# A change to a kernel

A Trainium2 kernel in raw Bass. Each change is traced through the code before it is run; then its result is given, and at the end why.

## The inputs

From the reference program:

~~~python
D_MODEL = 1024
BATCH = 1
SEQ = 512
DEPTH = 2
DEC_BATCH = 1
DEC_SEQ = 2048
PAST_LEN = 128
H_A = 6
HEAD_A = 64
A_W = H_A * HEAD_A
LORA_W = 64
LORA_A = 64
DECAY_SCALE = math.exp(-0.5)
H_B = 6
D_NOPE = 64
D_ROPE = 32
D_QK = D_NOPE + D_ROPE
D_V = 64
B_W = H_B * D_V
Q_RANK = 192
KV_RANK = 128
ROPE_THETA = 10000.0
Q_BLOCK = 128
C_GROUPS = 4
C_W = 256
C_GW = C_W // C_GROUPS
CHUNK = 128
D_MIX = A_W + B_W + C_W
CONV_W = 3
A_CONV_COLS = 3 * A_W + 2 * LORA_W + 2 * LORA_A
IN_COLS = A_CONV_COLS + A_W + Q_RANK + KV_RANK + D_ROPE + B_W + 3 * C_W
NORM_EPS = 1e-6
GN_EPS = 64e-5
kernel_name = "hybrid_rwkv7_mla_gmlp_encoder"
_drawn_inputs = setup_inputs
def setup_inputs(seed: int = 0) -> dict:
    key = jax.random.key(seed)
    ks = jax.random.split(key, 32)
    n = lambda i, shape: jax.random.normal(ks[i], shape, jnp.float32)
    D = D_MODEL
    conv_base = jnp.array([0.25, 1.0, 0.25], jnp.float32)[None, :, None]
    return {
        'x_prompt': n(0, (BATCH, SEQ, D)),
        'x_sample': n(1, (DEC_BATCH, DEC_SEQ, D)),
        'c_prompt': n(2, (BATCH, D)),
        'c_sample': n(3, (DEC_BATCH, D)),
        'norm_w': 1.0 + 0.02 * n(4, (DEPTH, D)),
        'ada_w': n(5, (DEPTH, D, 3 * D)) * (0.5 * D ** -0.5),
        'ada_b': 0.1 * n(6, (DEPTH, 3 * D)),
        'w_in': n(7, (DEPTH, D, IN_COLS)) * D ** -0.5,
        'conv_a': conv_base + 0.1 * n(8, (DEPTH, CONV_W, A_CONV_COLS)),
        'decay_w0': 0.5 * n(9, (DEPTH, 2, A_W)),
        'decay_up': n(10, (DEPTH, 2, LORA_W, A_W)) * (0.5 * LORA_W ** -0.5),
        'iclr_a0': 0.5 * n(11, (DEPTH, 2, A_W)),
        'iclr_up': n(12, (DEPTH, 2, LORA_A, A_W)) * (0.5 * LORA_A ** -0.5),
        'k_k': 0.85 + 0.05 * n(13, (DEPTH, A_W)),
        'k_a': 1.0 + 0.05 * n(14, (DEPTH, A_W)),
        'r_k': 0.1 * n(15, (DEPTH, H_A, HEAD_A)),
        'gn_w': 1.0 + 0.02 * n(16, (DEPTH, A_W)),
        'gn_b': 0.02 * n(17, (DEPTH, A_W)),
        'q_norm_w': 1.0 + 0.02 * n(18, (DEPTH, Q_RANK)),
        'w_uq': n(19, (DEPTH, Q_RANK, H_B * D_QK)) * Q_RANK ** -0.5,
        'kv_norm_w': 1.0 + 0.02 * n(20, (DEPTH, KV_RANK)),
        'w_ukv': n(21, (DEPTH, KV_RANK, H_B * (D_NOPE + D_V))) * KV_RANK ** -0.5,
        'qk_q_norm_w': 1.0 + 0.02 * n(22, (DEPTH, D_QK)),
        'qk_k_norm_w': 1.0 + 0.02 * n(23, (DEPTH, D_QK)),
        'sgu_ln_w': 1.0 + 0.02 * n(24, (DEPTH, C_W)),
        'sgu_ln_b': 0.02 * n(25, (DEPTH, C_W)),
        'w_s': n(26, (DEPTH, C_GROUPS, CHUNK, CHUNK)) * (0.5 * CHUNK ** -0.5),
        'b_s': 1.0 + 0.1 * n(27, (DEPTH, C_GROUPS, CHUNK)),
        'w_out': n(28, (DEPTH, D_MIX, D)) * D_MIX ** -0.5,
    }
def setup_inputs(seed=0):
    import zlib
    import numpy as np
    out = dict(_drawn_inputs(seed))
    spreads = {}
    factors = {'norm_w': 3.784,
     'decay_up': 3.206,
     'k_k': 200.0,
     'k_a': 3.819,
     'gn_w': 187.608,
     'gn_b': 190.743,
     'q_norm_w': 26.461,
     'w_uq': 3.477,
     'kv_norm_w': 29.683,
     'qk_q_norm_w': 29.965,
     'qk_k_norm_w': 27.729,
     'sgu_ln_w': 52.528,
     'sgu_ln_b': 48.112,
     'b_s': 12.842}
    for name, (base, spread) in spreads.items():
        noise = np.random.default_rng([zlib.crc32(name.encode()), seed]).standard_normal(out[name].shape)
        drawn = base * np.exp(spread * noise) if base else spread * noise
        out[name] = __import__('jax').numpy.asarray(drawn.astype(out[name].dtype))
    for name, factor in factors.items():
        out[name] = (out[name] * factor).astype(out[name].dtype)
    return out
~~~

## The kernel

This version passes the check below. Parts that the changes do not touch are left out, as marked.

~~~python
import itertools
import math
from contextlib import ExitStack, contextmanager
import numpy as np
import concourse.bass as bass
from concourse import mybir
F32 = mybir.dt.float32
ALU = mybir.AluOpType
ACT = mybir.ActivationFunctionType
AX = mybir.AxisListType
P = 128
D = 1024
KD = D // P
T0, T1 = 512, 2048
T = T0 + T1
G = 512
NG = T // G
TPG = G // P
NT = T // P
LAYERS = 2
HA, DH = 6, 64
BA = HA * DH // P
CH = 64
NCONV = 11
NFB = NCONV + BA
WF = NFB * P
DECAY = math.exp(-0.5)
HB, DQK, DN, DR, DV = 6, 96, 64, 32, 64
QR, KVR = 192, 128
CW, CG, CGW = 256, 4, 64
Z_CQ, Z_CKV, Z_KR, Z_GB, Z_U, Z_V, Z_GC, WT = 0, 192, 320, 352, 736, 992, 1248, 1504
LEVELS = (2, 4, 8, 16, 32)
C_NORM, C_ADAB, C_CONV, C_W0, C_A0, C_KK, C_KA, C_RK, C_GNW, C_GNB, C_QN, C_KVN, C_BS, C_ALL = np.cumsum(
    [0, 8, 16, 33, 6, 6, 3, 3, 3, 3, 3, 2, 1, 4]).tolist()
R_GATE, R_QKW, R_LNW, R_LNB, R_ALL = np.cumsum([0, 1024, 12 * DQK, CW, CW]).tolist()
# ... lines 36 to 55 stand in the diff
def stage(nc, names):
    with ExitStack() as ctx:
        sems = [ctx.enter_context(nc.semaphore(f"{n}_{next(STAGES)}")) for n in names.split()]
        with nc.Block() as block:
            yield (block, *sems)
        for s in sems:
            nc.sync.sem_clear(s)
        nc.all_engine_barrier()
class Chain:
    def __init__(self, eng, sem):
        self.eng, self.sem, self.n = eng, sem, 0
# ... lines 67 to 70 left out
    def wait(self, n=None):
        self.eng.wait_ge(self.sem, self.n if n is None else n)
def build(nc, d):
    ctx = ExitStack()
    with ctx:
        def sb(name, shape, c=ctx):
            return c.enter_context(nc.sbuf_tensor(name, shape, F32))
        ps = ctx.enter_context(nc.psum_tensor("ps", [P, 8, 512], F32))
        kc = sb("kc", [P, K_ALL])
        col = sb("col", [P, C_ALL])
        amod = sb("amod", [P, NG, 2, KD])
        eps = sb("eps", [P, 4])
        ident = kc[:, K_ID:K_ID + P]
        sems = dict(nc=nc, d=d, ps=ps, kc=kc, col=col, amod=amod, eps=eps, ident=ident)
        zero = sb("zero", [P, NFB, 2])
        with stage(nc, "copied loaded constant") as (block, copied, loaded, setd):
            @block.sync
            def _(sp):
                sp.dma_start(kc[:, :], d["consts"]).then_inc(loaded, 16)
                sp.dma_start(d["xs"], d["x"]).then_inc(copied, 16)
                sp.wait_ge(loaded, 16)
                sp.wait_ge(setd, 3)
                for c in (0, T + 2):
                    sp.dma_start(d["zf"].rearrange("(m p) t -> p m t", p=P)[:, :, c:c + 2], zero[:, :, :]).then_inc(copied, 16)
                sp.wait_ge(copied, 48)
            @block.vector
            def _(v):
                v.memset(zero[:, :, :], 0.0).then_inc(setd, 1)
                v.memset(eps[:, 0:3], -0.5).then_inc(setd, 1)
# ... lines 100 to 107 stand in the diff
            out_projection(l, **sems)
        with stage(nc, "copied") as (block, copied):
            @block.sync
            def _(sp):
                sp.dma_start(d["out"], d["xs"]).then_inc(copied, 16)
                sp.wait_ge(copied, 16)
def modulation(l, nc, d, ps, kc, col, amod, eps, ident):
    with ExitStack() as ctx:
        ada = ctx.enter_context(nc.sbuf_tensor("mod_ada", [P, KD, 3 * D], F32))
        ct = ctx.enter_context(nc.sbuf_tensor("mod_ct", [P, KD, 2], F32))
# ... lines 118 to 121 left out
        with stage(nc, "arrived silu modulated gates sent chain") as (
                block, arrived, silu, modulated, gates, sent, chain):
            @block.sync
            def _(sp):
                sp.dma_start(ct[:, :, :], d["c"]).then_inc(arrived, 16)
                sp.dma_start(col[:, :], d["cols"][bass.ds(l * P, P), :]).then_inc(arrived, 16)
                sp.dma_start(gb[:, :], d["rows"][bass.ds(l, 1), R_GATE:R_GATE + D].to_broadcast([2, D])).then_inc(arrived, 16)
                for h in range(2):
                    sp.dma_start(ada[:, 4 * h:4 * h + 4, :],
                                 d["ada_w"][:, bass.ds(l * KD + 4 * h, 4), :]).then_inc(arrived, 16)
                sp.wait_ge(gates, 2)
                for g in range(NG):
                    s = min(g, 1)
                    sp.dma_start(d["gate"][g:g + 1, :], gr[s:s + 1, :]).then_inc(sent, 16)
                sp.wait_ge(sent, 16 * NG)
            @block.scalar
            def _(a):
                a.wait_ge(arrived, 16 * 5)
                a.activation(sg[:, :, :], ct[:, :, :], ACT.Silu).then_inc(silu, 1)
            @block.tensor
            def _(pe):
# ... lines 143 to 147 left out
                last.then_inc(modulated, 1)
# ... lines 149 to 153 left out
                last.then_inc(modulated, 1)
            @block.vector
            def _(v):
                ch = Chain(v, chain)
                v.wait_ge(modulated, 1)
                v.wait_ge(arrived, 16 * 5)
                ch.link(v.tensor_tensor(mc[:, :, :], ps[:, 0, 0:32].rearrange("p (m s) -> p m s", s=2),
                                        col[:, C_ADAB:C_ADAB + 16].unsqueeze(2).to_broadcast([P, 16, 2]), ALU.add))
                ch.wait()
                for g in range(NG):
                    s = min(g, 1)
                    v.tensor_copy(amod[:, g, 1, :], mc[:, 0:8, s])
                    v.scalar_tensor_tensor(amod[:, g, 0, :], mc[:, 8:16, s], 1.0, col[:, C_NORM:C_NORM + 8],
                                           ALU.add, ALU.mult)
                v.wait_ge(modulated, 2)
# ... lines 169 to 278 stand in the diff
        dup = sb("dup", [P, 2, BA * P])
        halo = sb("halo", [P, 2])
        km = sb("km", [P, BA])
        rkb = sb("rkb", [P, BA, P])
        kk = sb("kk", [P, BA, G])
        tmp = sb("tmp", [P, BA, G])
        sg = sb("sg", [P, BA, G])
# ... lines 286 to 294 stand in the diff
            uses.add(("bonus", m), "dve")
        for e in range(2):
            for m in range(BA):
                uses.add(("w", e, m), "act")
            for m in range(BA):
                uses.add(("a", e, m), "act")
        with stage(nc, "up chain") as (block, up, chain):
            @block.sync
# ... lines 303 to 309 stand in the diff
                for m in range(BA):
# ... lines 311 to 352 stand in the diff
                            a.wait_ge(filled, uses.ready(("w", e, m)))
                            a.activation(sg[:, m, :], ps[:, uses.bank(("w", e, m)), :], ACT.Sigmoid,
                                         bias=col[:, C_W0 + e * BA + m:C_W0 + e * BA + m + 1]).then_inc(act_out, 1)
                        for m in range(BA):
# ... lines 357 to 390 stand in the diff
                    v.tensor_copy(halo[:, :], kc[:, K_HALO:K_HALO + 2 * NG].rearrange("p (g s) -> p g s", s=2)[:, bass.ds(g, 1), :].rearrange("p g s -> p (g s)")).then_inc(chain, 1)
                    ch.n += 1
                    v.wait_ge(z_in, 32)
                    ch.wait()
                    v.tensor_scalar(zc[:, :, 0:1], zc[:, :, 0:1], halo[:, 0:1], None, ALU.mult).then_inc(first, 1)
                    v.tensor_scalar(zc[:, :, G + 1:G + 2], zc[:, :, G + 1:G + 2], halo[:, 1:2], None, ALU.mult).then_inc(first, 1)
                    order = (9, 10, 3, 4, 5, 0, 1, 2, 6, 7, 8)
                    for n, m in enumerate(order):
                        v.wait_ge(first, 3 + n)
                        ch.link(v.scalar_tensor_tensor(cv[:, m, :], zc[:, m, 1:G + 1], col[:, C_CONV + NCONV + m:C_CONV + NCONV + m + 1],
                                                       cv[:, m, :], ALU.mult, ALU.add))
                        ch.wait()
                        v.scalar_tensor_tensor(cv[:, m, :], zc[:, m, 2:G + 2],
                                               col[:, C_CONV + 2 * NCONV + m:C_CONV + 2 * NCONV + m + 1],
                                               cv[:, m, :], ALU.mult, ALU.add).then_inc(conv, 1)
                    v.wait_ge(conv, 11)
                    r, k, val = cv[:, 0:3, :], cv[:, 3:6, :], cv[:, 6:9, :]
                    for m in range(BA):
                        last = v.tensor_scalar(kk[:, m, :], cv[:, 3 + m, :], col[:, C_KK + m:C_KK + m + 1], None, ALU.mult)
                        ch.link(last)
                    ch.wait()
                    v.tensor_tensor(zc[:, 3:6, 0:G], r, k, ALU.mult).then_inc(keys, 1)
# ... lines 413 to 431 stand in the diff
                            if e:
                                o, i = ip[:, m, ::-1], sg[:, m, ::-1]
                            last = v.tensor_tensor_scan(o, rst, i, 0.0, ALU.mult, ALU.add)
                        last.then_inc(decayed, 1)
# ... lines 436 to 441 stand in the diff
                        end = CH if e == 0 else 0
                        ch.link(v.tensor_copy(pe_[:, :, :], pw[:, :, :, end:end + 1].rearrange("p m c t -> p m (c t)")))
                        v.wait_ge(act_out, uses.emptied(("a", e, BA - 1))[1])
                        ch.link(v.tensor_tensor(tmp[:, :, :], aa[:, :, :], kk[:, :, :], ALU.mult))
                        ch.wait()
                        v.wait_ge(inverse, 2 + 2 * e)
                        ch.link(v.tensor_tensor(sc[:, :, 2, :], tmp[:, :, :], ip[:, :, :], ALU.mult))
                        for m in range(BA):
                            ch.link(v.tensor_scalar(aa[:, m, :], aa[:, m, :], col[:, C_KA + m:C_KA + m + 1], km[:, m:m + 1], ALU.mult, ALU.add))
# ... lines 451 to 453 left out
                        v.tensor_tensor(sc[:, :, 3, :], aa[:, :, :], ip[:, :, :], ALU.mult).then_inc(scaled_out, 1)
                        if e == 0:
                            v.wait_ge(gated, 1)
# ... lines 457 to 459 left out
                            last.then_inc(gated, 1)
def rwkv_scan(l, nc, d, ps, kc, col, amod, eps, ident):
    HD = HA // 2
    with ExitStack() as ctx:
        def sb(name, shape):
            return ctx.enter_context(nc.sbuf_tensor("scan_" + name, shape, F32))
# ... lines 466 to 482 left out
        uses = Uses()
# ... lines 484 to 518 left out
            def _(v):
                for e in range(2):
                    for c in range(2):
                        v.memset(S[e][c][:, :, :], 0.0).then_inc(zeroed, 1)
        with nc.Fori(0, NT) as i:
            with stage(nc, "in0 in1 filled act_out dve_out inverse0 pend_m masked kept sent chain") as (
                    block, in0, in1, filled, act_out, dve_out, inverse0, pend_m, masked, kept, sent, chain):
                arrived = (in0, in1)
                emptied = {"act": act_out, "dve": dve_out}
                tile = lambda e: i if e == 0 else NT - 1 - i
                def wait_for(eng, label):
                    name, n = uses.emptied(label)
                    eng.wait_ge(emptied[name], n)
                @block.sync
                def _(sp):
                    for e in range(2):
                        for m in range(BA):
                            sp.dma_start(src[e][:, m, :, :], d["sc"][(e * BA + m) * P:(e * BA + m + 1) * P, :, bass.ds(tile(e) * P, P)]).then_inc(arrived[e], 16)
                        sp.dma_start(vf[e][:, :, :], d["sv"][:, bass.ds(tile(e) * P, P)].rearrange("(m p) t -> p m t", p=P)).then_inc(arrived[e], 16)
                        sp.dma_start(pend[e][:, :, :], d["pe"][e * BA * P:(e + 1) * BA * P, bass.ds(tile(e) * 2, 2)].rearrange("(m p) t -> p m t", p=P)).then_inc(arrived[e], 16)
                    for e in range(2):
                        wait_for(sp, ("O", e))
                        sp.dma_start(d["oa"][bass.ds(tile(e) * P + e * T, P), :], out[e][:, :]).then_inc(sent, 16)
                    sp.wait_ge(sent, 32)
# ... lines 543 to 754 left out
def mla_prepare(l, nc, d, ps, kc, col, amod, eps, ident):
    NH2 = 2 * HB
    with ExitStack() as ctx:
        def sb(name, shape):
            return ctx.enter_context(nc.sbuf_tensor("mla_" + name, shape, F32))
# ... lines 760 to 764 left out
        ss = sb("ss", [P, 2, TPG, 2])
        cT = [sb(f"cT{j}", [P, 3, P]) for j in range(TPG)]
        qk = [sb(f"qk{j}", [P, NH2, DQK]) for j in range(TPG)]
        sq = [sb(f"sq{j}", [P, NH2, DQK]) for j in range(TPG)]
# ... lines 769 to 772 left out
        uses = Uses()
# ... lines 774 to 783 left out
            def _(sp):
                sp.dma_start(wuq[:, :, :], d["w_uq"][:, bass.ds(l * 2, 2), :]).then_inc(loaded, 16)
                sp.dma_start(wkv[:, :], d["w_ukv"][bass.ds(l * P, P), :]).then_inc(loaded, 16)
                sp.dma_start(wn[:, :, :].rearrange("p h f -> p (h f)"),
                             d["rows"][bass.ds(l, 1), R_QKW:R_QKW + NH2 * DQK].to_broadcast([P, NH2 * DQK])).then_inc(loaded, 16)
                sp.wait_ge(loaded, 48)
            @block.vector
            def _(v):
                for j in range(TPG):
                    v.memset(cT[j][:, :, :], 0.0).then_inc(zeroed, 1)
                    v.memset(va[j][:, :, :], 1.0).then_inc(zeroed, 1)
        with nc.Fori(0, NG) as g:
            with stage(nc, "z_in sq rs scaled filled act_out dve_out ropek squared summed rsn chain rotated sent") as (
                    block, z_in, sqd, rs, scaled, filled, act_out, dve_out, ropek, squared, summed, rsn, chain, rotated, sent):
                emptied = {"act": act_out, "dve": dve_out}
# ... lines 799 to 802 left out
                def _(sp):
                    sp.dma_start(zb[:, :, :], d["zt"][bass.ds(g * G, G), 0:Z_GB].rearrange("(j p) n -> p j n", p=P)).then_inc(z_in, 16)
                    sp.dma_start(rope[:, :, :], d["rope"][bass.ds(g * G, G), :].rearrange("(j p) n -> p j n", p=P)).then_inc(z_in, 16)
                    for j in range(TPG):
                        wait_for(sp, ("qkv", j, 3))
                        sp.dma_start(d["va"][bass.ds(g * G + j * P, P), :], va[j][:, :, :].rearrange("p h c -> p (h c)")).then_inc(sent, 16)
                    for j in range(TPG):
                        wait_for(sp, ("t", j, 0))
                        wait_for(sp, ("t", j, 2))
                        sp.dma_start(d["qkt"].rearrange("(h f) t -> f h t", f=DQK)[:, :, bass.ds(g * G + j * P, P)], qT[j][:, :, :]).then_inc(sent, 16)
                    sp.wait_ge(sent, 16 * 2 * TPG)
                @block.scalar
                def _(a):
                    a.wait_ge(z_in, 32)
                    for j in range(TPG):
                        squares = sq[j][:, :, :].rearrange("p h f -> p (h f)")
# ... lines 819 to 921 left out
def mla_attention(l, nc, d, ps, kc, col, amod, eps, ident):
    NS, NPB, LAG = 4, 4, 2
    seqs = [(0, T0), (T0, T1)]
    with ExitStack() as ctx:
        def sb(name, shape):
            return ctx.enter_context(nc.sbuf_tensor("att_" + name, shape, F32))
# ... lines 928 to 936 left out
        uses = Uses()
        rows = []
        for first, n in seqs:
# ... lines 940 to 950 left out
            def _(v):
                v.memset(K[DQK:DQK + 1, :], 1.0).then_inc(ones, 1)
        with nc.Fori(0, HB) as h:
            with stage(nc, "arrived filled act_out dve_out maxed scores exps values o_out turned rec_s normed sent") as (
                    block, arrived, filled, act_out, dve_out, maxed, scores, exps, values, o_out, turned, rec_s, normed, sent):
                emptied = {"act": act_out, "dve": dve_out}
                @block.sync
                def _(sp):
                    sp.dma_start(Q[0:DQK, :], d["qkt"][bass.ds(h * DQK, DQK), :]).then_inc(arrived, 16)
                    sp.dma_start(K[0:DQK, :], d["qkt"][bass.ds(h * DQK + HB * DQK, DQK), :]).then_inc(arrived, 16)
                    sp.dma_start(V[:, :, :], d["va"].rearrange("(n p) c -> p n c", p=P)[:, :, bass.ds(h * (DV + 1), DV + 1)]).then_inc(arrived, 16)
                    sp.wait_ge(normed, NG)
                    sp.dma_start(d["ob"].rearrange("(n p) c -> p n c", p=P)[:, :, bass.ds(h * DV, DV)], out[:, :, :]).then_inc(sent, 16)
                    sp.wait_ge(sent, 16)
                @block.tensor
                def _(pe):
# ... lines 967 to 988 left out
                    for n in range(len(blocks) + LAG):
# ... lines 990 to 994 left out
                        if n >= LAG:
                            g, kb = blocks[n - LAG]
                            pe.wait_ge(exps, n - LAG + 1)
                            first = n - LAG == 0 or blocks[n - LAG - 1][0] != g
# ... lines 999 to 1006 left out
                def _(a):
                    for g in range(NG):
                        u = ("row", g)
                        a.wait_ge(filled, uses.ready(u))
                        a.activation(Q[DQK:DQK + 1, g * G:(g + 1) * G], ps[DQK:DQK + 1, uses.bank(u), :], ACT.Copy, scale=-1.0).then_inc(act_out, 1)
                    for n in range(len(blocks)):
                        a.wait_ge(scores, n + 1)
                        if n >= NPB:
                            a.wait_ge(values, n - NPB + 1)
                        a.activation(pr[:, n % NPB, :], ps[:, n % NS, :], ACT.Exp, scale=DQK ** -0.5).then_inc(exps, 1)
                @block.vector
                def _(v):
                    for t, c, k0 in rows:
                        u = ("m", t, c)
                        v.wait_ge(filled, uses.ready(u))
                        dst = mx[:, t:t + 1] if t < T0 // P else part[:, t, c:c + 1]
# ... lines 1023 to 1039 left out
def out_projection(l, nc, d, ps, kc, col, amod, eps, ident):
# ... lines 1041 to 1043 left out
    with ExitStack() as ctx:
        def sb(name, shape):
            return ctx.enter_context(nc.sbuf_tensor("fin_" + name, shape, F32))
# ... lines 1047 to 1049 left out
        gate = sb("gate", [P, D])
        gn = sb("gn", [P, BA, G])
        bn = sb("bn", [P, BA, G])
# ... lines 1053 to 1059 left out
        st = sb("st", [P, TPG, 8])
        sm = sb("sm", [P, TPG, 3, HA])
        rv = sb("rv", [P, 2, TPG])
        uses = Uses()
# ... lines 1064 to 1074 left out
            def _(sp):
                sp.dma_start(wo[:, :, :], d["w_out"][:, bass.ds(l * KD, KD), :]).then_inc(loaded, 16)
                sp.dma_start(ws[:, :, :], d["w_s"][bass.ds(l * P, P), :].rearrange("p (g n) -> p g n", g=CG)).then_inc(loaded, 16)
                sp.dma_start(ln[:, :, :].rearrange("p a n -> p (a n)"), d["rows"][bass.ds(l, 1), R_LNW:R_LNW + 2 * CW].to_broadcast([P, 2 * CW])).then_inc(loaded, 16)
                sp.wait_ge(loaded, 48)
        with nc.Fori(0, NG) as g:
            with stage(nc, "in0 in1 in2 in3 gates silu yb_s filled act_out dve_out stats rsv lnd yc_s mean cent squared vars rsn ya_s chain sent") as (
# ... lines 1082 to 1084 left out
                emptied = {"act": act_out, "dve": dve_out}
# ... lines 1086 to 1131 left out
                def _(v):
# ... lines 1133 to 1179 left out
                    for j in R4:
                        for c in range(2):
                            u = ("p", j, c)
                            w = slice(512 * c, 512 * (c + 1))
                            v.wait_ge(filled, uses.ready(u))
                            v.tensor_tensor(tmp[:, c, 0:512], ps[:, uses.bank(u), :], gate[:, w], ALU.mult).then_inc(dve_out, 1)
# ... lines 1186 to 1188 left out
                def _(pe):
                    def bank_free(u):
                        f = uses.former(u)
                        if f:
                            pe.wait_ge(emptied[f[0]], f[1])
# ... lines 1194 to 1223 left out
def shape_constants():
# ... lines 1225 to 1229 left out
    first = (a // 2 == b // 2)
# ... lines 1231 to 1252 left out
def kernel(**i):
# ... lines 1254 to 1263 left out
    col = np.concatenate([cols(a["norm_w"]), cols(a["ada_b"][:, 0:2 * D]), cols(a["conv_a"]), cols(a["decay_w0"]),
# ... lines 1265 to 1269 left out
    arrays = {
        "x": np.concatenate([a["x_prompt"][0], a["x_sample"][0]], axis=0),
        "c": np.stack([a["c_prompt"][0], a["c_sample"][0]]).reshape(2, KD, P).transpose(2, 1, 0),
        "consts": consts, "rope": rope, "cols": col.reshape(L * P, C_ALL), "rows": rows,
        "ada_w": a["ada_w"].reshape(L * KD, P, 3 * D), "w_f": w_f.reshape(L * KD, P, WF),
        "w_t": a["w_in"][:, :, WF:].reshape(L * KD, P, WT), "w_out": a["w_out"].reshape(L * KD, P, D),
# ... lines 1276 to 1278 left out
    }
    arrays = {n: np.ascontiguousarray(v) for n, v in arrays.items()}
    nc = _bacc.Bacc("TRN2", target_bir_lowering=False, num_devices=1)
# ... lines 1282 to 1288 stand in the diff
        d[n] = nc.dram_tensor("s_" + n, shape, F32, kind="Internal").ap()
    d["out"] = nc.dram_tensor("out", (T, D), F32, kind="ExternalOutput").ap()
    build(nc, d)
    r = _run(nc, [{"in_" + n: v for n, v in arrays.items()}], core_ids=[0])
    y = r.results[0]["out"]
    return y[None, 0:T0], y[None, T0:]
~~~

## The check

Each version is built for the chip and then run in the instruction-level simulator with its race detector on. The run must end, and the outputs must be finite and agree with the reference within bounds. A version can fail by a data race, a semaphore race, a deadlock, NaN or inf, wrong values, a read of memory that it has not written, or a refusal by the build. The simulator fills memory that was never written with NaN and refuses most reads of bytes that still belong to an earlier tile.

## Change 1, to the kernel above

~~~diff
--- before.py
+++ after.py
@@ -36,20 +36,20 @@
 K_ID, K_BD, K_MA, K_MX, K_MXT, K_LV, K_RST, K_KEEP, K_HALO, K_ALL = np.cumsum(
     [0, 128, 128, 1024, 256, 256, 640, 512, 40, 10]).tolist()
 class Uses:
-    def __init__(self):
-        self.order, self.at, self.n = [], {}, {"act": 0, "dve": 0}
+    def __init__(self, banks=8, base=0):
+        self.order, self.at, self.n, self.banks, self.base = [], {}, {"act": 0, "dve": 0}, banks, base
     def add(self, label, engine):
         self.n[engine] += 1
         self.at[label] = len(self.order)
         self.order.append((engine, self.n[engine]))
     def bank(self, label):
-        return self.at[label] % 8
+        return self.base + self.at[label] % self.banks
     def ready(self, label):
         return self.at[label] + 1
     def emptied(self, label):
         return self.order[self.at[label]]
     def former(self, label):
-        n = self.at[label] - 8
+        n = self.at[label] - self.banks
         return self.order[n] if n >= 0 else None
 STAGES = itertools.count()
 @contextmanager
@@ -100,8 +100,8 @@
                 v.memset(eps[:, 3:4], 1.0).then_inc(setd, 1)
         with nc.Fori(0, LAYERS) as l:
             modulation(l, **sems)
-            in_projection(l, **sems)
-            rwkv_prepare(l, **sems)
+            feature_projection(l, **sems)
+            token_projection(l, **sems)
             rwkv_scan(l, **sems)
             mla_prepare(l, **sems)
             mla_attention(l, **sems)
@@ -169,110 +169,102 @@
                 for j in range(2):
                     v.tensor_tensor(gr[:, 512 * j:512 * (j + 1)], ps[0:2, 1 + j, :],
                                     gb[:, 512 * j:512 * (j + 1)], ALU.add).then_inc(gates, 1)
-def in_projection(l, nc, d, ps, kc, col, amod, eps, ident):
+def feature_projection(l, nc, d, ps, kc, col, amod, eps, ident):
     with ExitStack() as ctx:
-        wf = ctx.enter_context(nc.sbuf_tensor("proj_wf", [P, KD, WF], F32))
-        wt = ctx.enter_context(nc.sbuf_tensor("proj_wt", [P, KD, WT], F32))
-        xt = ctx.enter_context(nc.sbuf_tensor("proj_xt", [P, TPG, D], F32))
-        hT = ctx.enter_context(nc.sbuf_tensor("proj_hT", [P, KD, G], F32))
+        def sb(name, shape):
+            return ctx.enter_context(nc.sbuf_tensor("feat_" + name, shape, F32))
         NB = 6
-        st = ctx.enter_context(nc.sbuf_tensor("proj_st", [P, NB, 512], F32))
-        cur = ctx.enter_context(nc.sbuf_tensor("proj_cur", [P, 2, KD], F32))
-        ss = ctx.enter_context(nc.sbuf_tensor("proj_ss", [P, 3, TPG], F32))
+        wf = sb("wf", [P, KD, WF])
+        x = sb("x", [P, TPG, D])
+        hT = sb("hT", [P, KD, G])
+        st = sb("st", [P, NB, G])
+        cur = sb("cur", [P, 2, KD])
+        ss = sb("ss", [P, 3, TPG])
         with stage(nc, "weights") as (block, weights):
             @block.sync
             def _(sp):
                 sp.dma_start(wf[:, :, :], d["w_f"][:, bass.ds(l * KD, KD), :]).then_inc(weights, 16)
-                sp.wait_ge(weights, 32)
-            @block.scalar
-            def _(a):
-                a.dma_start(wt[:, :, :], d["w_t"][:, bass.ds(l * KD, KD), :]).then_inc(weights, 16)
+                sp.wait_ge(weights, 16)
         uses = Uses()
         for k in range(KD):
             uses.add(("h", k), "dve")
-        outs = [("f", m, 0, G) for m in range(NFB)]
-        outs += [("t", j, c, min(c + 512, WT)) for j in range(TPG) for c in range(0, WT, 512)]
-        for n, o in enumerate(outs):
-            uses.add(o, "act" if n % 2 else "dve")
+        for m in range(NFB):
+            uses.add(("f", m), "act" if m % 2 else "dve")
         with nc.Fori(0, NG) as g:
-            with stage(nc, "x_in sq rs scaled filled act_out dve_out modv s0 s1 s2 s3 s4 s5") as (
-                    block, x_in, sq, rs, scaled, filled, act_out, dve_out, modv, *sent):
+            with stage(nc, "x_in square_sums roots scaled filled act_out dve_out modulated kept s0 s1 s2 s3 s4 s5") as (
+                    block, x_in, square_sums, roots, scaled, filled, act_out, dve_out, modulated, kept, *sent):
                 out_of = {"act": act_out, "dve": dve_out}
                 @block.sync
                 def _(sp):
-                    sp.dma_start(xt[:, :, :], d["xs"][bass.ds(g * G, G), :].rearrange("(j p) n -> p j n", p=P)).then_inc(x_in, 16)
-                    for n, o in enumerate(outs):
-                        eng, c = uses.emptied(o)
+                    sp.dma_start(x[:, :, :], d["xs"][bass.ds(g * G, G), :].rearrange("(j p) n -> p j n", p=P)).then_inc(x_in, 16)
+                    sp.wait_ge(dve_out, KD)
+                    sp.dma_start(d["ht"][:, bass.ds(g * G, G)].rearrange("(k p) t -> p k t", p=P), hT[:, :, :]).then_inc(kept, 16)
+                    for m in range(NFB):
+                        eng, c = uses.emptied(("f", m))
                         sp.wait_ge(out_of[eng], c)
-                        kind, m, a, b = o
-                        dst = (d["zf"][m * P:(m + 1) * P, bass.ds(g * G + 2, G)] if kind == "f"
-                               else d["zt"][bass.ds(g * G + m * P, P), a:b])
-                        sp.dma_start(dst, st[:, n % NB, 0:b - a]).then_inc(sent[n % NB], 16)
+                        sp.dma_start(d["zf"][m * P:(m + 1) * P, bass.ds(g * G + 2, G)], st[:, m % NB, :]).then_inc(sent[m % NB], 16)
+                    sp.wait_ge(kept, 16)
                     for i in range(NB):
-                        sp.wait_ge(sent[i], 16 * len(range(i, len(outs), NB)))
+                        sp.wait_ge(sent[i], 16 * len(range(i, NFB, NB)))
                 @block.scalar
                 def _(a):
                     a.wait_ge(x_in, 16)
                     for j in range(TPG):
-                        a.activation(hT[:, 2 * j:2 * j + 2, :], xt[:, j, :].rearrange("p (a n) -> p a n", a=2), ACT.Square,
-                                     accum_out=ss[:, 0, j:j + 1]).then_inc(sq, 1)
-                    for n, o in enumerate(outs):
-                        if uses.emptied(o)[0] == "act":
-                            if n >= NB:
-                                a.wait_ge(sent[n % NB], 16 * (n // NB))
-                            a.wait_ge(filled, uses.ready(o))
-                            w = o[3] - o[2]
-                            a.activation(st[:, n % NB, 0:w], ps[:, uses.bank(o), 0:w], ACT.Copy).then_inc(act_out, 1)
+                        a.activation(hT[:, 2 * j:2 * j + 2, :], x[:, j, :].rearrange("p (a n) -> p a n", a=2), ACT.Square,
+                                     accum_out=ss[:, 0, j:j + 1]).then_inc(square_sums, 1)
+                    for m in range(1, NFB, 2):
+                        if m >= NB:
+                            a.wait_ge(sent[m % NB], 16 * (m // NB))
+                        a.wait_ge(filled, uses.ready(("f", m)))
+                        a.activation(st[:, m % NB, :], ps[:, uses.bank(("f", m)), :], ACT.Copy).then_inc(act_out, 1)
                 @block.gpsimd
                 def _(p):
-                    p.wait_ge(sq, TPG)
-                    p.tensor_scalar(ss[:, 1, :], ss[:, 0, :], 1.0 / D, 1e-6, ALU.mult, ALU.add).then_inc(rs, 1)
-                    p.wait_ge(rs, 1)
-                    p.tensor_tensor(ss[:, 2, :], ss[:, 1, :], eps[:, 0:1].to_broadcast([P, TPG]), ALU.pow).then_inc(rs, 1)
+                    p.wait_ge(square_sums, TPG)
+                    p.tensor_scalar(ss[:, 1, :], ss[:, 0, :], 1.0 / D, 1e-6, ALU.mult, ALU.add).then_inc(roots, 1)
+                    p.wait_ge(roots, 1)
+                    p.tensor_tensor(ss[:, 2, :], ss[:, 1, :], eps[:, 0:1].to_broadcast([P, TPG]), ALU.pow).then_inc(roots, 1)
                 @block.vector
                 def _(v):
-                    v.tensor_copy(cur[:, :, :], amod[:, bass.ds(g, 1), :, :].rearrange("p g a k -> p (g a) k")).then_inc(modv, 1)
-                    v.wait_ge(rs, 2)
-                    for j in range(TPG):
-                        v.tensor_scalar(xt[:, j, :], xt[:, j, :], ss[:, 2, j:j + 1], None, ALU.mult).then_inc(scaled, 1)
-                    v.wait_ge(modv, 1)
+                    v.tensor_copy(cur[:, :, :], amod[:, bass.ds(g, 1), :, :].rearrange("p g a k -> p (g a) k")).then_inc(modulated, 1)
+                    v.wait_ge(roots, 2)
+                    for j in range(TPG):
+                        v.tensor_scalar(x[:, j, :], x[:, j, :], ss[:, 2, j:j + 1], None, ALU.mult).then_inc(scaled, 1)
+                    v.wait_ge(modulated, 1)
                     for k in range(KD):
                         v.wait_ge(filled, uses.ready(("h", k)))
                         v.tensor_scalar(hT[:, k, :], ps[:, uses.bank(("h", k)), :], cur[:, 0, k:k + 1],
                                         cur[:, 1, k:k + 1], ALU.mult, ALU.add).then_inc(dve_out, 1)
-                    for n, o in enumerate(outs):
-                        if uses.emptied(o)[0] == "dve":
-                            if n >= NB:
-                                v.wait_ge(sent[n % NB], 16 * (n // NB))
-                            v.wait_ge(filled, uses.ready(o))
-                            w = o[3] - o[2]
-                            v.tensor_copy(st[:, n % NB, 0:w], ps[:, uses.bank(o), 0:w]).then_inc(dve_out, 1)
+                    for m in range(0, NFB, 2):
+                        if m >= NB:
+                            v.wait_ge(sent[m % NB], 16 * (m // NB))
+                        v.wait_ge(filled, uses.ready(("f", m)))
+                        v.tensor_copy(st[:, m % NB, :], ps[:, uses.bank(("f", m)), :]).then_inc(dve_out, 1)
                 @block.tensor
                 def _(pe):
                     pe.wait_ge(scaled, TPG)
                     for k in range(KD):
                         for j in range(TPG):
                             last = pe.transpose(ps[:, uses.bank(("h", k)), j * P:(j + 1) * P],
-                                                xt[:, j, k * P:(k + 1) * P], ident)
+                                                x[:, j, k * P:(k + 1) * P], ident)
                         last.then_inc(filled, 1)
                     pe.wait_ge(dve_out, KD)
-                    for o in outs:
-                        eng, c = uses.former(o)
+                    for m in range(NFB):
+                        u = ("f", m)
+                        eng, c = uses.former(u)
                         pe.wait_ge(out_of[eng], c)
-                        kind, m, a, b = o
                         for k in range(KD):
-                            if kind == "f":
-                                last = pe.matmul(ps[:, uses.bank(o), :], wf[:, k, m * P:(m + 1) * P], hT[:, k, :],
-                                                 start=(k == 0), stop=(k == KD - 1))
-                            else:
-                                last = pe.matmul(ps[:, uses.bank(o), 0:b - a], hT[:, k, m * P:(m + 1) * P],
-                                                 wt[:, k, a:b], start=(k == 0), stop=(k == KD - 1))
+                            last = pe.matmul(ps[:, uses.bank(u), :], wf[:, k, m * P:(m + 1) * P], hT[:, k, :],
+                                             start=(k == 0), stop=(k == KD - 1))
                         last.then_inc(filled, 1)
-def rwkv_prepare(l, nc, d, ps, kc, col, amod, eps, ident):
+def token_projection(l, nc, d, ps, kc, col, amod, eps, ident):
     with ExitStack() as ctx:
         def sb(name, shape):
             return ctx.enter_context(nc.sbuf_tensor("prep_" + name, shape, F32))
         NC8 = G // CH
+        NB = 3
+        wt = sb("wt", [P, KD, WT])
+        hT = sb("hT", [P, KD, G])
+        st = sb("st", [P, NB, 512])
         zc = sb("zc", [P, NCONV, G + 2])
         cv = sb("cv", [P, NCONV, G])
         ga = sb("ga", [P, BA, G])
@@ -286,9 +278,13 @@
         aa = sb("aa", [P, BA, G])
         pw = sb("pw", [P, BA, NC8, CH + 1])
         ip = sb("ip", [P, BA, G])
-        scs = [sb(f"sc{e}", [P, BA, 4, G]) for e in range(2)]
+        sc = sb("sc", [P, BA, 4, G])
         pes = [sb(f"pe{e}", [P, BA, NC8]) for e in range(2)]
-        uses = Uses()
+        tiles = Uses(4, 0)
+        pieces = [(j, c, min(c + 512, WT)) for j in range(TPG) for c in range(0, WT, 512)]
+        for u in pieces:
+            tiles.add(u, "act")
+        uses = Uses(4, 4)
         for m in range(BA):
             uses.add(("kk", m), "act")
         for m in range(BA):
@@ -303,7 +299,8 @@
             def _(sp):
                 sp.dma_start(dup[:, 0, :], d["decay_up"][bass.ds(l * P, P), :]).then_inc(up, 16)
                 sp.dma_start(dup[:, 1, :], d["iclr_up"][bass.ds(l * P, P), :]).then_inc(up, 16)
-                sp.wait_ge(up, 32)
+                sp.dma_start(wt[:, :, :], d["w_t"][:, bass.ds(l * KD, KD), :]).then_inc(up, 16)
+                sp.wait_ge(up, 48)
             @block.vector
             def _(v):
                 v.tensor_scalar(km[:, :], col[:, C_KA:C_KA + BA], -1.0, 1.0, ALU.mult, ALU.add).then_inc(chain, 1)
@@ -311,42 +308,65 @@
                     v.tensor_scalar(rkb[:, m, :], kc[:, K_BD:K_BD + P], col[:, C_RK + m:C_RK + m + 1], None,
                                     ALU.mult).then_inc(chain, 1)
         with nc.Fori(0, NG) as g:
-            with stage(nc, "z_in first conv lora squares filled act_out dve_out keys scaled_out decayed inverse sent  chain gated") as (
-                    block, z_in, first, conv, lora, squares, filled, act_out, dve_out, keys, scaled_out, decayed, inverse, sent,
+            with stage(nc, "h_in z_filled z_out s0 s1 s2 dir_sent z_in first conv lora_in squares filled act_out dve_out keys scaled_out decayed inverse sent  chain gated") as (
+                    block, h_in, z_filled, z_out, s0, s1, s2, dir_sent, z_in, first, conv, lora_in, squares, filled, act_out, dve_out, keys, scaled_out, decayed, inverse, sent,
                     chain, gated):
+                piece_sent = (s0, s1, s2)
                 @block.sync
                 def _(sp):
                     sp.dma_start(zc[:, :, :], d["zf"][0:NCONV * P, bass.ds(g * G + 1, G + 2)].rearrange("(m p) t -> p m t", p=P)).then_inc(z_in, 16)
+                    sp.dma_start(hT[:, :, :], d["ht"][:, bass.ds(g * G, G)].rearrange("(k p) t -> p k t", p=P)).then_inc(h_in, 16)
                     sp.dma_start(ga[:, :, :], d["zf"][NCONV * P:NFB * P, bass.ds(g * G + 2, G)].rearrange("(m p) t -> p m t", p=P)).then_inc(z_in, 16)
-                    sp.wait_ge(conv, NCONV)
-                    sp.dma_start(d["sv"][:, bass.ds(g * G, G)].rearrange("(m p) t -> p m t", p=P), cv[:, 6:9, :]).then_inc(sent, 16)
+                    def store_direction(e):
+                        sp.wait_ge(scaled_out, e + 1)
+                        for m in range(BA):
+                            sp.dma_start(d["sc"][(e * BA + m) * P:(e * BA + m + 1) * P, :, bass.ds(g * G, G)],
+                                         sc[:, m, :, :]).then_inc(dir_sent, 16)
+                        sp.dma_start(d["pe"][e * BA * P:(e + 1) * BA * P, bass.ds(g * NC8, NC8)].rearrange("(m p) t -> p m t", p=P),
+                                     pes[e][:, :, :]).then_inc(dir_sent, 16)
+                    for n, (j, c0, c1) in enumerate(pieces):
+                        sp.wait_ge(z_out, n + 1)
+                        sp.dma_start(d["zt"][bass.ds(g * G + j * P, P), c0:c1], st[:, n % NB, 0:c1 - c0]).then_inc(piece_sent[n % NB], 16)
+                        if n == 4:
+                            sp.wait_ge(conv, NCONV)
+                            sp.dma_start(d["sv"][:, bass.ds(g * G, G)].rearrange("(m p) t -> p m t", p=P), cv[:, 6:9, :]).then_inc(sent, 16)
+                        if n == 8:
+                            store_direction(0)
                     sp.wait_ge(gated, 2)
                     sp.dma_start(d["gn"][:, bass.ds(g * G, G)].rearrange("(m p) t -> p m t", p=P), ga[:, :, :]).then_inc(sent, 16)
                     sp.dma_start(d["bn"][:, bass.ds(g * G, G)].rearrange("(m p) t -> p m t", p=P), zc[:, 8:11, 0:G]).then_inc(sent, 16)
-                    for e in range(2):
-                        sp.wait_ge(scaled_out, e + 1)
-                        for m in range(BA):
-                            sp.dma_start(d["sc"][(e * BA + m) * P:(e * BA + m + 1) * P, :, bass.ds(g * G, G)],
-                                         scs[e][:, m, :, :]).then_inc(sent, 16)
-                        sp.dma_start(d["pe"][e * BA * P:(e + 1) * BA * P, bass.ds(g * NC8, NC8)].rearrange("(m p) t -> p m t", p=P),
-                                     pes[e][:, :, :]).then_inc(sent, 16)
-                    sp.wait_ge(sent, 16 * 11)
+                    store_direction(1)
+                    for i in range(NB):
+                        sp.wait_ge(piece_sent[i], 16 * len(range(i, len(pieces), NB)))
+                    sp.wait_ge(sent, 16 * 3)
+                    sp.wait_ge(dir_sent, 16 * 8)
                 @block.scalar
                 def _(a):
+                    def empty(n0, n1):
+                        for n in range(n0, n1):
+                            j, c0, c1 = pieces[n]
+                            if n >= NB:
+                                a.wait_ge(piece_sent[n % NB], 16 * (n // NB))
+                            a.wait_ge(z_filled, n + 1)
+                            a.activation(st[:, n % NB, 0:c1 - c0], ps[:, tiles.bank(pieces[n]), 0:c1 - c0], ACT.Copy).then_inc(z_out, 1)
                     a.wait_ge(z_in, 32)
                     a.wait_ge(first, 2)
                     for m in (9, 10, 3, 4, 5, 0, 1, 2, 6, 7, 8):
                         a.activation(cv[:, m, :], zc[:, m, 0:G], ACT.Copy,
                                      scale=col[:, C_CONV + m:C_CONV + m + 1]).then_inc(first, 1)
                     a.wait_ge(conv, 1)
-                    a.activation(cv[:, 9, :], cv[:, 9, :], ACT.Tanh).then_inc(lora, 1)
+                    a.activation(cv[:, 9, :], cv[:, 9, :], ACT.Tanh).then_inc(lora_in, 1)
                     a.wait_ge(keys, 1)
                     a.activation(tmp[:, :, :], kk[:, :, :], ACT.Square).then_inc(squares, 1)
+                    empty(0, 3)
                     for m in range(BA):
                         a.wait_ge(filled, uses.ready(("kk", m)))
                         a.activation(tmp[:, m, :], ps[:, uses.bank(("kk", m)), :], ACT.Sqrt).then_inc(act_out, 1)
+                    empty(3, 4)
+                    a.activation(zc[:, 0:3, 0:G], ga[:, :, :], ACT.Silu).then_inc(gated, 1)
                     for e in range(2):
                         if e:
+                            empty(6, 9)
                             a.wait_ge(decayed, 1)
                             a.wait_ge(scaled_out, 1)
                         for m in range(BA):
@@ -357,34 +377,56 @@
                             a.wait_ge(filled, uses.ready(("a", e, m)))
                             a.activation(aa[:, m, :], ps[:, uses.bank(("a", e, m)), :], ACT.Sigmoid,
                                          bias=col[:, C_A0 + e * BA + m:C_A0 + e * BA + m + 1]).then_inc(act_out, 1)
+                        empty(*((4, 6) if e == 0 else (9, 11)))
                         a.wait_ge(decayed, 1 + e)
                         at = 1 if e == 0 else 0
                         a.activation(pw[:, :, :, at:at + CH], ip[:, :, :].rearrange("p m (c t) -> p m c t", t=CH), ACT.Exp,
                                      scale=-DECAY).then_inc(inverse, 1)
                         a.activation(ip[:, :, :], ip[:, :, :], ACT.Exp, scale=DECAY).then_inc(inverse, 1)
-                        if e == 0:
-                            a.activation(zc[:, 0:3, 0:G], ga[:, :, :], ACT.Silu).then_inc(gated, 1)
+                    empty(11, len(pieces))
                 @block.tensor
                 def _(pe):
+                    def project(n0, n1):
+                        for n in range(n0, n1):
+                            j, c0, c1 = pieces[n]
+                            if n >= 4:
+                                pe.wait_ge(z_out, n - 3)
+                            for k in range(KD):
+                                last = pe.matmul(ps[:, tiles.bank(pieces[n]), 0:c1 - c0], hT[:, k, j * P:(j + 1) * P], wt[:, k, c0:c1],
+                                                 start=(k == 0), stop=(k == KD - 1))
+                            last.then_inc(z_filled, 1)
+                    def lora(kind, e):
+                        n = "wa".index(kind)
+                        for m in range(BA):
+                            u = (kind, e, m)
+                            f = uses.former(u)
+                            pe.wait_ge(act_out if f[0] == "act" else dve_out, f[1])
+                            pe.matmul(ps[:, uses.bank(u), :], dup[DH * e:DH * e + DH, n, m * P:(m + 1) * P],
+                                      cv[DH * e:DH * e + DH, 9 + n, :], start=True, stop=True).then_inc(filled, 1)
+                    pe.wait_ge(h_in, 16)
+                    project(0, 3)
                     pe.wait_ge(squares, 1)
                     for m in range(BA):
                         pe.matmul(ps[:, uses.bank(("kk", m)), :], kc[:, K_BD:K_BD + P], tmp[:, m, :],
                                   start=True, stop=True).then_inc(filled, 1)
-                    pe.wait_ge(keys, 1)
+                    project(3, 4)
                     for m in range(BA):
                         u = ("bonus", m)
+                        f = uses.former(u)
+                        if f:
+                            pe.wait_ge(act_out, f[1])
                         pe.matmul(ps[:, uses.bank(u), :], rkb[:, m, :], zc[:, 3 + m, 0:G], start=True, stop=True).then_inc(filled, 1)
-                    pe.wait_ge(lora, 1)
+                    project(4, 5)
+                    pe.wait_ge(lora_in, 1)
                     pe.wait_ge(conv, 2)
-                    for e in range(2):
-                        for n, kind in enumerate("wa"):
-                            for m in range(BA):
-                                u = (kind, e, m)
-                                f = uses.former(u)
-                                if f:
-                                    pe.wait_ge(act_out if f[0] == "act" else dve_out, f[1])
-                                pe.matmul(ps[:, uses.bank(u), :], dup[DH * e:DH * e + DH, n, m * P:(m + 1) * P],
-                                          cv[DH * e:DH * e + DH, 9 + n, :], start=True, stop=True).then_inc(filled, 1)
+                    lora("w", 0)
+                    project(5, 6)
+                    lora("a", 0)
+                    project(6, 10)
+                    lora("w", 1)
+                    project(10, 11)
+                    lora("a", 1)
+                    project(11, len(pieces))
                 @block.vector
                 def _(v):
                     ch = Chain(v, chain)
@@ -413,19 +455,19 @@
                     for m in range(BA):
                         v.wait_ge(act_out, m + 1)
                         ch.link(v.tensor_scalar(tmp[:, m, :], tmp[:, m, :], 1e-12, None, ALU.max))
+                    for m in range(BA):
+                        v.wait_ge(filled, uses.ready(("bonus", m)))
+                        v.tensor_tensor(zc[:, 8 + m, 0:G], ps[:, uses.bank(("bonus", m)), :], cv[:, 6 + m, :], ALU.mult).then_inc(dve_out, 1)
                     ch.wait()
                     ch.link(v.reciprocal(tmp[:, :, :], tmp[:, :, :]))
                     ch.wait()
                     ch.link(v.tensor_tensor(kk[:, :, :], kk[:, :, :], tmp[:, :, :], ALU.mult))
-                    for m in range(BA):
-                        v.wait_ge(filled, uses.ready(("bonus", m)))
-                        v.tensor_tensor(zc[:, 8 + m, 0:G], ps[:, uses.bank(("bonus", m)), :], cv[:, 6 + m, :], ALU.mult).then_inc(dve_out, 1)
                     rst = kc[:, K_RST:K_RST + G]
                     for e in range(2):
                         at, before = (1, 0) if e == 0 else (0, 1)
                         one = 0 if e == 0 else CH
                         v.wait_ge(act_out, uses.emptied(("w", e, BA - 1))[1])
-                        sc, pe_ = scs[e], pes[e]
+                        pe_ = pes[e]
                         v.memset(pw[:, :, :, one:one + 1], 1.0)
                         for m in range(BA):
                             o, i = ip[:, m, :], sg[:, m, :]
@@ -436,6 +478,8 @@
                         v.wait_ge(inverse, 1 + 2 * e)
                         now = pw[:, :, :, at:at + CH]
                         prev = pw[:, :, :, before:before + CH]
+                        if e:
+                            v.wait_ge(dir_sent, 16 * 4)
                         c4 = lambda x: x.rearrange("p m (c t) -> p m c t", t=CH)
                         ch.link(v.tensor_tensor(c4(sc[:, :, 1, :]), c4(r), now, ALU.mult))
                         ch.link(v.tensor_tensor(c4(sc[:, :, 0, :]), c4(kk[:, :, :]), prev, ALU.mult))
@@ -1282,7 +1326,7 @@
     d = {n: nc.dram_tensor("in_" + n, v.shape, F32, kind="ExternalInput").ap() for n, v in arrays.items()}
     for n in ("ada_w", "w_f", "w_t", "w_out", "w_uq"):
         d[n] = d[n].rearrange("k p n -> p k n")
-    scratch = {"xs": (T, D), "gate": (NG, D), "zf": (NFB * P, T + 4), "zt": (T, WT), "sc": (2 * BA * P, 4, T), "sv": (BA * P, T),
+    scratch = {"xs": (T, D), "gate": (NG, D), "zf": (NFB * P, T + 4), "zt": (T, WT), "ht": (D, T), "sc": (2 * BA * P, 4, T), "sv": (BA * P, T),
                "pe": (2 * BA * P, T // CH), "gn": (BA * P, T), "bn": (BA * P, T), "oa": (2 * T, HA * DH), "ob": (T, HB * DV),
                "qkt": (2 * HB * DQK, T), "va": (T, HB * (DV + 1))}
     for n, shape in scratch.items():
~~~

### Trace

1. The hunks in order.
 - `Uses` gains `banks` and `base`. `bank` and `former` use them, and the defaults 8 and 0 keep the other callers as they were.
 - The layer body calls `feature_projection`, then `token_projection`.
 - `feature_projection` keeps only the zf products and adds a store of hT to `d["ht"]` on the new semaphore `kept`.
 - `token_projection` takes wt, hT, a three-slot st and a single `sc`. `tiles` uses banks 0-3 and `uses` banks 4-7.
 - The setup stage loads wt under `up`, now waited at 48.
 - The loop stage gains h_in, z_filled, z_out, s0-s2 and dir_sent. It interleaves `project`/`empty` with the RWKV work, moves the Silu earlier, drops the PE wait on `keys`, and moves the bonus multiply up.
 - Vector waits `dir_sent` before reusing sc.
 - Scratch gains `ht` of (D, T).

2. Space in `token_projection`, in bytes per partition. wt 48128, hT 16384, st 6144, zc 22616, cv 22528 and ga 6144 make 121944. dup 3072, halo and km 20, rkb 1536, five buffers (kk, tmp, sg, aa, ip) 30720, pw 6240, sc 24576 and pes 192 bring 188300. The persistent buffers are kc 2994*4 = 11976, col 364, amod 320, eps 16 and zero 112, or 12788. The total is 201088 against about 212992 usable, so it fits. `feature_projection` is smaller (wf 57344, x and hT 32768, st 12288).

3. Feature banks. h0..h7 take indices 0..7 with dve counts 1..8, and f_m has index 8+m. f0 is emptied at dve 9, f1 at act 1. The former of f0 is dve 1; the former of f8 is f0 at dve 9; the former of f13 is f5 at act 3. Vector runs even m and scalar odd m, matching `uses.add`. Slots: m=6 waits s0>=16, m=12 waits s0>=32. The final counts are 3,3,2,2,2,2 for 14 stores, as `len(range(i, NFB, NB))` gives.

4. Can the ht store see an unfinished or overwritten hT? It follows `sp.wait_ge(dve_out, KD)`, and the first eight dve_out increments are exactly the hT writes. The Square scratch writes to hT come before `square_sums`, hence before them. Nothing writes hT later in the stage, and `sp.wait_ge(kept, 16)` precedes the barrier. The token stage's load is therefore ordered in DRAM, and all five groups cover `ht` before any read.

5. Token pieces: 4 x 3 = 12, widths 512, 512, 480, bank n%4. PE piece 4 waits z_out>=1, piece 9 waits 6, piece 11 waits 8. In each case that is the emptying of piece n-4. Scalar empties in order 0-2, 3, 4-5, 6-8, 9-10, 11, so z_out counts pieces. Each matmul group is alone in its bank and starts with `start=(k == 0)`.

6. The `uses` table with four banks from 4: kk0-2 in 4,5,6; bonus 7,4,5; w0 6,7,4; a0 5,6,7; w1 4,5,6; a1 7,4,5. Formers: bonus0 none, bonus1 act 1, bonus2 act 2. For w0 they are act 3, dve 1, dve 2; for a0 dve 3, act 4, act 5; for w1 act 6,7,8; for a1 act 9,10,11. The code in `lora` omits `if f`, but its smallest index is 6, so f exists. PE issues kk, bonus, w0, a0, w1, a1, which matches `ready`. The two bank sets are disjoint.

7. Is there a cycle? PE does 0-2 once h_in arrives, then needs squares. Scalar posts squares before `empty(0, 3)`, so neither blocks. The kk sqrt follows, and `empty(3, 4)` needs piece 3, which PE issues before bonus, and s0>=16, which sync reaches after z_out 1. Vector's max loop needs act 3, then the bonus multiplies need PE's bonus. PE's w0 needs dve 2 and a0 needs dve 3, all supplied. PE issues piece 5 before a0, so scalar's `empty(4, 6)` after a0 is fed.

8. Direction 1. Scalar `empty(6, 9)` needs PE's 6-8 (z_out 3,4,5, already there) and DMAs 3,4,5. Sync passes DMA 4, then waits conv 11, met long before, and goes on to 5. After z_out 9, sync stores piece 8 and waits scaled_out 1. Vector gives that from inverse 2 and act 9, which need sync's DMAs 0 to 2 only, all issued before this wait, and no later store. PE piece 9 waits z_out 6, piece 10 waits 7. Scalar's `empty(9, 11)` needs DMAs 6 and 7, both issued before the scaled_out wait. Piece 11 needs DMA 8. Nothing loops.

9. Reuse of sc. Vector at e=1 waits `dir_sent` 64 before its first sc write. Direction 0 has three sc stores plus one pe store, 16 each. The Trainium skill's DMA page warns that two in-flight DMAs on one semaphore can fill a partial count, but 64 is the whole sum here. Direction 1's DMAs wait scaled_out 2, which comes after. The st slots are likewise safe: DMA 3 follows activation 3, which waited s0>=16.

10. Removed `pe.wait_ge(keys, 1)`: does bonus read zc[3:6] too soon? PE has waited squares 1, and that Square was issued after scalar's wait on keys 1, so the write is ordered.

11. Early Silu into zc[0:3]. The convolution reads of zc must be finished. `keys` is issued after `v.wait_ge(conv, 11)`, and scalar has waited on it. ga is loaded under z_in 32, which scalar waited on. Vector's reader waits `gated` 1. The lines of that reader are left out but unchanged.

12. Bonus multiply moved. zc[8:11] is no longer read by the convolution, and cv[6:9] is final. The normalised kk, read into sc[0], was followed by the bonus ops before; is it still ordered? Vector waits inverse 1, behind scalar's wait on decayed, which the last scan posts. The skill's PSUM page calls the VectorE queue strict FIFO, and kk's multiply precedes that scan. bonus3's completion is also behind act 9, via dve 3 and a0, before gated 2.

13. Finals: sent has sv, gn, bn = 48; dir_sent 128; each piece semaphore 64. All match. wt and dup are complete at `up` 48 before the loop. zt is first read in `mla_prepare`, after the barrier. The `lora` semaphore is renamed, so the PE function `lora` shadows nothing needed.

14. Forecast: no fault found. The riskiest new access is vector's rewrite of the single `sc` while direction 0's stores may still read it. `v.wait_ge(dir_sent, 16 * 4)` closes it, and the wait order around `if n == 8` does not form a cycle. The remaining doubt lies in the left-out gating lines.

Verdict before the run: it passes the check (chance of passing: 90 in 100).

### Result

The version passed the check.

## Why change 1 passed

A near version failed with a semaphore race:

~~~text
SemaphoreRace: Pool (I-1393) drains, which waits for semaphore $146 sent_46 to reach 96, the software DGE's count for the DMAs it queued on it, but the semaphore is at 48 after being decremented or cleared without a dma_reset: on hardware Pool is still waiting (dma_reset the semaphore before clearing it).
~~~

From that version to this one:

~~~diff
--- before.py
+++ after.py
@@ -318,26 +318,27 @@
                     sp.dma_start(hT[:, :, :], d["ht"][:, bass.ds(g * G, G)].rearrange("(k p) t -> p k t", p=P)).then_inc(h_in, 16)
                     sp.dma_start(ga[:, :, :], d["zf"][NCONV * P:NFB * P, bass.ds(g * G + 2, G)].rearrange("(m p) t -> p m t", p=P)).then_inc(z_in, 16)
+                    def store_direction(e):
+                        sp.wait_ge(scaled_out, e + 1)
+                        for m in range(BA):
+                            sp.dma_start(d["sc"][(e * BA + m) * P:(e * BA + m + 1) * P, :, bass.ds(g * G, G)],
+                                         sc[:, m, :, :]).then_inc(dir_sent, 16)
+                        sp.dma_start(d["pe"][e * BA * P:(e + 1) * BA * P, bass.ds(g * NC8, NC8)].rearrange("(m p) t -> p m t", p=P),
+                                     pes[e][:, :, :]).then_inc(dir_sent, 16)
                     for n, (j, c0, c1) in enumerate(pieces):
                         sp.wait_ge(z_out, n + 1)
                         sp.dma_start(d["zt"][bass.ds(g * G + j * P, P), c0:c1], st[:, n % NB, 0:c1 - c0]).then_inc(piece_sent[n % NB], 16)
+                        if n == 4:
+                            sp.wait_ge(conv, NCONV)
+                            sp.dma_start(d["sv"][:, bass.ds(g * G, G)].rearrange("(m p) t -> p m t", p=P), cv[:, 6:9, :]).then_inc(sent, 16)
+                        if n == 8:
+                            store_direction(0)
+                    sp.wait_ge(gated, 2)
+                    sp.dma_start(d["gn"][:, bass.ds(g * G, G)].rearrange("(m p) t -> p m t", p=P), ga[:, :, :]).then_inc(sent, 16)
+                    sp.dma_start(d["bn"][:, bass.ds(g * G, G)].rearrange("(m p) t -> p m t", p=P), zc[:, 8:11, 0:G]).then_inc(sent, 16)
+                    store_direction(1)
                     for i in range(NB):
                         sp.wait_ge(piece_sent[i], 16 * len(range(i, len(pieces), NB)))
                     sp.wait_ge(sent, 16 * 3)
                     sp.wait_ge(dir_sent, 16 * 8)
-                @block.gpsimd
-                def _(p):
-                    p.wait_ge(conv, NCONV)
-                    p.dma_start(d["sv"][:, bass.ds(g * G, G)].rearrange("(m p) t -> p m t", p=P), cv[:, 6:9, :]).then_inc(sent, 16)
-                    for e in range(2):
-                        p.wait_ge(scaled_out, e + 1)
-                        for m in range(BA):
-                            p.dma_start(d["sc"][(e * BA + m) * P:(e * BA + m + 1) * P, :, bass.ds(g * G, G)],
-                                        sc[:, m, :, :]).then_inc(dir_sent, 16)
-                        p.dma_start(d["pe"][e * BA * P:(e + 1) * BA * P, bass.ds(g * NC8, NC8)].rearrange("(m p) t -> p m t", p=P),
-                                    pes[e][:, :, :]).then_inc(dir_sent, 16)
-                        if e == 0:
-                            p.wait_ge(gated, 2)
-                            p.dma_start(d["gn"][:, bass.ds(g * G, G)].rearrange("(m p) t -> p m t", p=P), ga[:, :, :]).then_inc(sent, 16)
-                            p.dma_start(d["bn"][:, bass.ds(g * G, G)].rearrange("(m p) t -> p m t", p=P), zc[:, 8:11, 0:G]).then_inc(sent, 16)
                 @block.scalar
                 def _(a):
~~~

The place that could most easily have broken is the queue that issues the token stage's stores. `stage` ends every trip of the `nc.Fori(0, NG)` loop with `nc.sync.sem_clear(s)` and no `dma_reset`.

In the near version, `@block.gpsimd` issued the sv, gn and bn stores on `sent`: 3 × 16 = 48 per trip. The message has Pool's drain waiting for 96 while `sent_46` stands at 48. That is likely the second trip: the software DGE's own count went on from 48 to 96, while the cleared semaphore climbed only to 48. The other semaphore fed from Pool, `dir_sent`, would meet the same mismatch (not run).

The deciding rule comes from the message: a semaphore that software-DGE DMAs increment must be reset with `dma_reset` before it is cleared. The skill pages say that DMAs issued from GpSimd are SWDGE and those from SP are HWDGE.

Here `sp.dma_start(...)` inside `@block.sync`, `store_direction` included, issues every store, so Pool keeps no count in this stage. `sp.wait_ge(sent, 16 * 3)` and `sp.wait_ge(dir_sent, 16 * 8)` finish the stores before the clear.

Moving the stores to sync put them in line with the piece stores. `store_direction(0)` comes after piece 8, and scalar needs only piece stores up to 5 before it works on direction 1, so no cycle forms.

On a chip. No chip run of this version is shown, and a pass in the simulator leaves that open.

The trace in hindsight. The forecast was right. Steps 7 to 9 decided it: the single sync queue forms no cycle, and `v.wait_ge(dir_sent, 16 * 4)` takes the whole 64 of direction 0. The space sum of 201088 bytes and the bank tables recount correctly.

Step 12 is false in "bonus3's completion": the labels run from 0 to 2, and the third is `("bonus", 2)`, whose `dve_out` count is 3. Its order still holds.

The trace never asked which DMA queue meets `sem_clear`, the point that the near version fails on; step 13 checked only totals. Step 11's gating reader and step 13's first reader of zt rested partly on left-out lines; the pass settles both for the simulator only.

To carry over. When stores move between sync and gpsimd inside a looped stage that clears its semaphores, check which queue increments each cleared semaphore and whether a `dma_reset` precedes the clear for those fed from gpsimd. Then walk the new queue's order for cycles with the engines that reuse the stored buffers.
